# A change to a kernel

A Trainium2 kernel in raw Bass. Each change is traced through the code before it is run; then its result is given, and at the end why.

## The inputs

From the reference program:

~~~python
D_MODEL = 1024
BATCH = 1
SEQ = 512
DEPTH = 2
N_MIXERS = 2
EXPAND = 2
D_INNER = EXPAND * D_MODEL
EPS = 1e-6
HG_DK = 128
HG_HEADS = D_INNER // HG_DK
HG_DV = D_INNER // HG_HEADS
HG_CHUNK = 32
ATT_HEAD_DIM = 128
ATT_HEADS = D_INNER // ATT_HEAD_DIM
DILATED_GROUPS = ((128, 1), (512, 4), (2048, 16))
N_GROUPS = len(DILATED_GROUPS)
ATT_BLOCK = 128
N_BUCKETS = 32
MAX_DISTANCE = 2048
N_A = (DEPTH + 1) // 2
N_B = DEPTH // 2
ATT_IN_COLS = (3 * N_GROUPS + 1) * D_INNER
HG_IN_COLS = 4 * D_INNER
kernel_name = "hgrn2_dilated_swa_interleaved_hybrid"
_drawn_inputs = setup_inputs
def setup_inputs(seed: int = 0) -> dict:
    key = jax.random.key(seed)
    ks = jax.random.split(key, 10)
    f32 = jnp.float32
    x = jax.random.normal(ks[0], (BATCH, SEQ, D_MODEL), f32)
    ln_g = 1.0 + 0.02 * jax.random.normal(ks[1], (DEPTH, D_MODEL), f32)
    hg_w_in = jax.random.normal(ks[2], (N_A, D_MODEL, HG_IN_COLS), f32) * D_MODEL ** -0.5
    hg_lb_logits = 0.1 * jax.random.normal(ks[3], (DEPTH + 1, D_INNER), f32)
    hg_norm_g = 1.0 + 0.02 * jax.random.normal(ks[4], (N_A, D_INNER), f32)
    hg_w_out = jax.random.normal(ks[5], (N_A, D_INNER, D_MODEL), f32) * D_INNER ** -0.5
    att_w_in = jax.random.normal(ks[6], (N_B, D_MODEL, ATT_IN_COLS), f32) * D_MODEL ** -0.5
    att_w_out = jax.random.normal(ks[7], (N_B, D_INNER, D_MODEL), f32) * D_INNER ** -0.5
    rel_bias = 0.2 * jax.random.normal(ks[8], (N_BUCKETS, N_GROUPS * ATT_HEADS), f32)
    final_g = 1.0 + 0.02 * jax.random.normal(ks[9], (D_MODEL,), f32)
    return {"x": x, "ln_g": ln_g, "hg_w_in": hg_w_in, "hg_lb_logits": hg_lb_logits,
            "hg_norm_g": hg_norm_g, "hg_w_out": hg_w_out, "att_w_in": att_w_in,
            "att_w_out": att_w_out, "rel_bias": rel_bias, "final_g": final_g}
def setup_inputs(seed=0):
    import zlib
    import numpy as np
    out = dict(_drawn_inputs(seed))
    spreads = {}
    factors = {}
    for name, (base, spread) in spreads.items():
        noise = np.random.default_rng([zlib.crc32(name.encode()), seed]).standard_normal(out[name].shape)
        drawn = base * np.exp(spread * noise) if base else spread * noise
        out[name] = __import__('jax').numpy.asarray(drawn.astype(out[name].dtype))
    for name, factor in factors.items():
        out[name] = (out[name] * factor).astype(out[name].dtype)
    return out
~~~

## The kernel

This version passes the check below. Parts that the changes do not touch are left out, as marked.

~~~python
import itertools
from contextlib import ExitStack
import numpy as np
import concourse.bass as bass
from concourse import mybir
F32 = mybir.dt.float32
F32R = mybir.dt.float32r
ALU = mybir.AluOpType
ACT = mybir.ActivationFunctionType
AX = mybir.AxisListType
ds = bass.ds
P = 128
S = 512
# ... lines 14 to 17 left out
HQ = 4
NQ = H // HQ
ST = S // P
CH = 32
NC = P // CH
GROUPS = 3
RES = 4
BUCKETS = 32
EPS = 1e-6
QSCALE = float(P) ** -0.5
MASKED = -1e30
LN_MAX = 2.0 ** 63
SLOTS = 4
TW = 1024
BANKS = 3
EXT = 384
class Layer:
    def __init__(self, tile0, event0, value0, per_head, groups):
        self.value0 = value0
        self.per_head, self.groups = per_head, groups
        self.tile0, self.event0 = tile0, event0
        self.pro = 4 * groups
        self.heads = HQ * per_head
        self.T = self.heads + self.pro + 4
        self.EV = self.heads + self.pro + 8
        assert self.T % SLOTS == 0 and self.EV % BANKS == 0 and tile0 % SLOTS == 0
        self.tiles = self.pro + (NQ - 1) * self.T + self.heads + 4
        self.events = self.pro + (NQ - 1) * self.EV + self.heads + 16
    def tile(self, q, n):
        first = self.tile0 + n + (0 if q is None else self.pro)
        off = 0 if q is None else q * self.T
        turn = 0 if q is None else q * (self.T // SLOTS)
        return off + first, first % SLOTS, turn + first // SLOTS
    def event(self, q, n):
        first = self.event0 + n + (0 if q is None else self.pro)
        off = 0 if q is None else q * self.EV
        turn = 0 if q is None else q * (self.EV // BANKS)
        return off + first, first % BANKS, turn + first // BANKS
    def kind(self, n, last):
        if n < self.heads:
            return "head", n // self.per_head, n % self.per_head
        n -= self.heads
        if not last:
            if n < self.pro:
                return "value", n // 4, n % 4
            n -= self.pro
        return "out", 0, n
    def quad_tiles(self, last):
        return self.heads + 4 + (0 if last else self.pro)
HG = Layer(0, 0, 0, 3, 1)
AT = Layer(HG.tiles, HG.events, 3 * NQ * HG.groups, 7, GROUPS)
HG_COLS = (1 * W, 0 * W, 3 * W)
AT_COLS = (0, W, 3 * W, 4 * W, 6 * W, 7 * W, 9 * W)
HG_VALUE = (2 * W,)
AT_VALUE = (2 * W, 5 * W, 8 * W)
IN_LOOP = (2, 0, 1)
F_, Q_, G_ = 0, 1, 2
Q0, K0, Q1, K1, Q2, K2, GA = range(7)
LINKS_HG = 4 * 5
LINKS_AT = 4 * 8
CLASSES = 4
MEM = P // CLASSES
PAIR = P + MEM
STEPS = P // (CLASSES * RES)
TILES = [(0, 0)] + [(b, c) for b in range(1, ST) for c in (b - 1, b)] + [(r, g) for g in (1, 2) for r in range(RES)]
NATURAL = 2 * ST - 1
TURNED = NATURAL + RES
BATCHES = [range(i, min(i + 4, TURNED)) for i in range(0, TURNED, 4)]
def program(nc, x, ln_g, hg_w_in, hg_lb, hg_norm, hg_w_out, at_w_in, at_w_out, rel_bias, final_g,
            consts, classes, relmask, out):
    ctx = ExitStack()
    with ctx:
        def sb(name, shape, dt=F32):
            return ctx.enter_context(nc.sbuf_tensor(name, shape, dt))
        def sem(name):
            return ctx.enter_context(nc.semaphore(name))
        x_v = x.rearrange("(t p) d -> t p d", p=P)
        out_v = out.rearrange("(t p) d -> t p d", p=P)
        w_in = {HG: hg_w_in.rearrange("(k p) n -> p k n", p=P), AT: at_w_in.rearrange("(k p) n -> p k n", p=P)}
# ... lines 97 to 103 stand in the diff
        lb = sb("lb", [P, H])
        ident = sb("ident", [P, P])
        causal = sb("causal", [P, 2, P])
        restart = sb("restart", [P, S])
        ones = sb("ones", [P, P])
        ones_r = sb("ones_r", [P, P], F32R)
        u = {"hi": sb("u_hi", [P, KT, S], F32R), "lo": sb("u_lo", [P, KT, S], F32R)}
        hT = sb("hT", [P, KT, S])
        raw = sb("raw", [P, SLOTS, TW])
        w = {"hi": sb("w_hi", [P, SLOTS, TW], F32R), "lo": sb("w_lo", [P, SLOTS, TW], F32R)}
        y = {"hi": sb("y_hi", [P, HQ, S], F32R), "lo": sb("y_lo", [P, HQ, S], F32R)}
        v_sb = [sb(f"v{g}", [P, ST, S]) for g in range(GROUPS)]
        y_f = sb("y_f", [P, S])
        eg = sb("eg", [P, S])
        sg = sb("sg", [P, S])
        tmp = sb("tmp", [P, 2, S])
        osq_hi, osq_lo = sb("osq_hi", [P, S], F32R), sb("osq_lo", [P, S], F32R)
        osq = {"hi": osq_hi[:, :], "lo": osq_lo[:, :]}
        rstd = sb("rstd", [P, S])
        rows = sb("rows", [P, 10, S])
        ef, fg, kk, lnf, bb, eb, enb, kend, turned_row, sT = [rows[:, i, :] for i in range(10)]
        turned_keys = turned_row[:, 0:(ST - 1) * P].rearrange("p (q n b) -> p q n b", q=NC, n=CH)
        sq_sum = rows[:, 0, :]
        qx = sb("qx", [P, ST, NC + 1, NC, CH])
        aft = sb("aft", [P, S])
        kT = sb("kT", [P, P, ST - 1])
        keys_of = lambda b: kT[:, :, b]
        state = sb("state", [P, ST - 1, P])
        qk = sb("qk", [P, 6, S])
        flat_rows = rows[:, :, :].rearrange("p a b -> p (a b)")
        pT = flat_rows[:, 0:len(TILES) * P].rearrange("p (a b) -> p a b", b=P)
        probs = flat_rows[:, 4 * S:8 * S].rearrange("p (a b) -> p a b", b=2 * P)
        pT_far = flat_rows[:, 0:TURNED * P].rearrange("p (i t n) -> p i t n", i=NC, n=CH)
        bias_n = sb("bias_n", [P, 2 * P])
        bias_r = sb("bias_r", [P, PAIR])
        same_class = sb("same_class", [P, CLASSES])
        def staged(q, group, s):
            if q is None:
                return rows[:, 4 + s if group == 1 else 4 + s if s < 2 else 6 + s, :]
            return rows[:, 8 + s % 2, :] if group == 1 else qk[:, s, :]
        staged_hg = qk[:, 4:6, :]
        stat = sb("stat", [P, 2, 2, ST])
        stat_o = sb("stat_o", [P, 2, 2, ST])
        negm = sb("negm", [P, 2 * ST])
        both = sb("both", [P, 2, 2, ST])
        merge = sb("merge", [P, 2, 2, ST])
        share = sb("share", [P, 2, ST])
        tail = sb("tail", [P, ST, NC + 1])
        undo = sb("undo", [P, ST, NC])
        cols = sb("cols", [P, 16])
        oml = sb("oml", [P, H])
        eps = sb("eps", [P, 1])
        nat = [v_sb[1 + t // 2][:, 2 * (t % 2):2 * (t % 2) + 2, :] for t in range(ST)]
        spare = [qk[:, 4:6, :], rows[:, 8:10, :], qk[:, 4:6, :], rows[:, 8:10, :]]
        prow = probs[:, :, :].rearrange("p a b -> p (a b)")
        qx_flat = qx[:, :, :, :, :].rearrange("p a r j c -> p (a r j c)")
        turned = qx_flat[:, 0:TURNED * P].rearrange("p (j t n) -> p j t n", j=NC, n=CH)
        ext_sb = qk[:, 0:4, :].rearrange("p a b -> p (a b)")[0:H, 0:GROUPS * EXT]
        def q_steps(b, r, j, n):
            at = ((b * (NC + 1) + r) * NC + j) * CH
            return bass.AP(qx_flat.tensor, qx_flat.offset + at, [list(qx_flat.ap[0]), [(NC + 1) * CH, n], [1, CH]])
        relb_sb = bias_n[0:H, 0:GROUPS * BUCKETS]
        fg_bc = v_sb[0][:, 0:2, :].rearrange("p a b -> p (a b)")
        proj = [ctx.enter_context(nc.psum_tensor(f"proj{i}", [P, S], F32)) for i in range(BANKS)]
        inner = [ctx.enter_context(nc.psum_tensor(f"inner{i}", [P, S], F32)) for i in range(5)]
        p_sc, p_kT, p_U, p_O, p_ss = inner
        p_S = inner[0:2]
        p_T = (inner[2], inner[4], inner[1])
        x_loaded = [sem(f"x_loaded{i}") for i in range(ST)]
        const_loaded = [sem(f"const_loaded{i}") for i in range(8)]
        loaded = [sem(f"loaded{i}") for i in range(SLOTS)]
        bank_free = [sem(f"bank_free{i}") for i in range(BANKS)]
        def sems(names):
            return [sem(n) for n in names.split()]
        ones_ready, ones_r_ready, eps_ready, x_T, x_copied = sems("ones_ready ones_r_ready eps_ready x_T x_copied")
        x_squared, x_rstd_step, x_rstd, diag_ready, rstd_spread = sems("x_squared x_rstd_step x_rstd diag_ready rstd_spread")
        param_T, param_ready, lb_step, lb_exp = sems("param_T param_ready lb_step lb_exp")
        gain_T, gain_ready, half_hi_ready, half_w_ready = sems("gain_T gain_ready half_hi_ready half_w_ready")
        ext_ready, ext_stored, bias_stored = sems("ext_ready ext_stored bias_stored")
        sp_met, pool_met = sems("sp_met pool_met")
        hi_ready, w_ready, value_tile_done, proj_done = sems("hi_ready w_ready value_tile_done proj_done")
        raw_hi_ready, raw_ready = sems("raw_hi_ready raw_ready")
        sq_ready, sq_added, feature_sums = sems("sq_ready sq_added feature_sums")
        rcol_step, rcol_ready, rstd_step = sems("rcol_step rcol_ready rstd_step")
        rstd_ready, u_made, u_hi_ready, u_ready = sems("rstd_ready u_made u_hi_ready u_ready")
        link_hg, link_at = sems("link_hg link_at")
        sigf_bounded, sigf_step, sigf_ready = sems("sigf_bounded sigf_step sigf_ready")
        sigma_bounded, sigma_step, sigma_ready = sems("sigma_bounded sigma_step sigma_ready")
# ... lines 192 to 198 stand in the diff
        O_done, y_made, y_hi_ready, y_ready = sems("O_done y_made y_hi_ready y_ready")
        nat_done, res_done, nat_logits = sems("nat_done res_done nat_logits")
        res_logits, nat_probs, res_probs, bias_used = sems("res_logits nat_probs res_probs bias_used")
        stat_a, stat_b, merge_in, merge_exp = sems("stat_a stat_b merge_in merge_exp")
        scaled, T_done, T_even, T_odd = sems("scaled T_done T_even T_odd")
        spread_out = sem("spread_out")
        blocks_turned, pT_moved = sems("blocks_turned pT_moved")
        r_moved = [sem(f"r_moved{s}") for s in range(ST)]
        v_moved = [sem(f"v_moved{s}") for s in range(ST)]
        v_turned = [sem(f"v_turned{i}") for i in range(2)]
        fin_T, fin_base, fin_sq, fin_step, fin_rstd, fin_ready = sems("fin_T fin_base fin_sq fin_step fin_rstd fin_ready")
        fin_gained, fin_scaled = sems("fin_gained fin_scaled")
        bias_loaded = [sem("bias_n_loaded"), sem("bias_r_loaded")]
        out_stored = [sem(f"out_stored{i}") for i in range(2 * ST)]
        def head(q, h):
            return q * HQ + h
        OWN_KEYS = 2
        def by_transfer(last, h):
# ... lines 217 to 222 stand in the diff
            with eng.Fori(0, NQ - 1) as q:
                body(q, False)
            body(NQ - 1, True)
        def wait_turn(eng, met, signal, value):
            eng.wait_ge(signal, value)
            eng.sem_inc(met, 1)
        def wait_emptied(eng, layer, q, e):
            _, bank, before = layer.event(q, e)
            eng.wait_ge(bank_free[bank], before + 1)
        def wait_tile_done(eng, layer, q, n, last):
            if q is None:
                kind, group, part = "value", n // 4, n % 4
                count, e = layer.value0 + 3 * group + part + 1, 4 * group + 3
            else:
                kind, group, part = layer.kind(n, last)
                count = layer.value0 + 3 * layer.groups * (q + 1) + 3 * group + part + 1
                e = {"head": n, "value": layer.heads + 4 * group + 3,
                     "out": layer.heads + (8 if last else layer.pro) + 2 * part + 1}[kind]
            if kind == "value" and part < 3:
                eng.wait_ge(value_tile_done, count)
            else:
                eng.wait_ge(proj_done, layer.event(q, e)[0] + 1)
        def value_bank(layer, q, e):
            first = 0 if q is None else layer.heads
            if layer is AT and q is None and e < ST:
                return inner[e]
            if layer is AT and q is None and e == 2 * ST - 1:
                return inner[ST]
            if layer is HG and q is None and e == ST - 1:
                return inner[0]
            if layer is AT and q is not None and e == first + 2 * ST - 1:
                return inner[0]
            return proj[layer.event(q, e)[1]]
        def final_bank(t, half):
            if t < 2:
                return (inner[0], inner[1], inner[2], inner[4])[2 * t + half]
            if t == 2 and half == 0:
                return inner[3]
            return proj[AT.event(NQ - 1, AT.heads + KT - 4 + 2 * (t - 2) + half)[1]]
        block = ctx.enter_context(nc.Block())
        @block.sync
        def _(sp):
            def tile_source(layer, q, kind, group, part, in_loop):
                if kind == "head":
                    cols = (HG_COLS if layer is HG else AT_COLS)[part]
                    return w_in[layer][:, :, ds(head(q, group) * P + cols, P)], KT
                if kind == "value":
                    col = HG_VALUE[0] if layer is HG else AT_VALUE[IN_LOOP[group] if in_loop else group]
                    return w_in[layer][:, 2 * part:2 * part + 2, ds(q * (HQ * P) + col, HQ * P)], 2
                return w_out[layer][:, ds(q * HQ, HQ), part * 2 * P:(part + 1) * 2 * P], HQ
            def load(slot, source, k):
                sp.dma_start(raw[:, slot, :].rearrange("p (k n) -> p k n", k=k), source).then_inc(loaded[slot], 16)
            def load_after(layer, q, n, last):
                number, slot, _ = layer.tile(q, n)
                ahead = n + SLOTS
                if q is None:
                    where = (None, "value", ahead // 4, ahead % 4) if ahead < layer.pro else \
                        (0, *layer.kind(ahead - layer.pro, False))
                elif ahead < layer.quad_tiles(last):
                    what = layer.kind(ahead, last)
                    where = (q + 1 if what[0] == "value" else q, *what)
                elif not last:
                    where = (q + 1, *layer.kind(ahead - layer.T, False))
                elif layer is HG:
                    where, layer = (None, "value", 0, ahead - layer.quad_tiles(last)), AT
                else:
                    return
                wait_turn(sp, sp_met, w_ready, number + 1)
                load(slot, *tile_source(layer, 0 if where[0] is None else where[0], *where[1:], where[0] is not None))
            def load_x(t):
                sp.dma_start(nat[t].rearrange("p a b -> p (a b)"), x_v[t]).then_inc(x_loaded[t], 16)
            load_x(0)
            sp.dma_start(ident[:, :], consts[:, 0:P]).then_inc(const_loaded[0], 16)
            sp.dma_start(prow[0:16, P:2 * P], ln_g.rearrange("r (h p) -> (r h) p", p=P)).then_inc(const_loaded[3], 16)
            for t in range(1, ST):
                load_x(t)
            for n in range(1, SLOTS):
                load(n, *tile_source(HG, 0, "value", 0, n, False))
            sp.dma_start(prow[0:48, 0:P], hg_lb.rearrange("r (h p) -> (r h) p", p=P)).then_inc(const_loaded[1], 16)
            sp.dma_start(prow[48:64, 0:P], hg_norm.rearrange("r (h p) -> (r h) p", p=P)).then_inc(const_loaded[2], 16)
            sp.dma_start(causal[:, :, :].rearrange("p a b -> p (a b)"), consts[:, P:3 * P]).then_inc(const_loaded[4], 16)
            sp.dma_start(restart[:, :], consts[:, 3 * P:3 * P + S]).then_inc(const_loaded[4], 16)
            sp.dma_start(ext_sb, relmask).then_inc(const_loaded[6], 16)
            sp.dma_start(same_class[:, :], classes).then_inc(const_loaded[7], 16)
            with nc.allow_non_contiguous_dma("bias table with the heads on partitions"):
                sp.dma_start(relb_sb, rel_bias.rearrange("b (g h) -> h (b g)", g=GROUPS)).then_inc(const_loaded[5], 16)
            for layer in (HG, AT):
                for n in range(layer.pro):
                    load_after(layer, None, n, False)
# ... lines 312 to 317 stand in the diff
            own = [i for i in range(2 * ST) if i != 2 * ST - 2]
            for n, i in enumerate(own):
                sp.wait_ge(fin_ready, n + 1)
                sp.dma_start(out_v[i // 2, :, (i % 2) * S:(i % 2 + 1) * S], nat[i // 2][:, i % 2, :])\
                    .then_inc(out_stored[i], 16)
            for s in out_stored:
                sp.wait_ge(s, 16)
            sp.wait_ge(ext_stored, 16)
        @block.gpsimd
        def _(pool):
            nc.gpsimd.memset(ones[:, :], 1.0).then_inc(ones_ready, 1)
            def load_bias(g):
                pool.dma_start(bias_n[:, :], bias_dram[ds(g, 1), :, 0:2 * P].rearrange("a p n -> p (a n)"))\
                    .then_inc(bias_loaded[0], 16)
                pool.dma_start(bias_r[:, :], bias_dram[ds(g, 1), :, 2 * P:2 * P + PAIR].rearrange("a p n -> p (a n)"))\
                    .then_inc(bias_loaded[1], 16)
            pool.wait_ge(const_loaded[5], 16)
            pool.wait_ge(const_loaded[6], 16)
            def turn_chunks(q):
                for s in (1, 3):
                    _, bank, filled = HG.event(q, s + (0 if q is None else HG.heads))
                    wait_turn(pool, pool_met, bank_free[bank], filled + 1)
                    for c in range(NC):
                        pool.dma_start(v_sb[0][c * CH:(c + 1) * CH, s, :],
                                       staged_hg[(NC - 1 - c) * CH:(NC - c) * CH, s // 2, :]).then_inc(v_turned[s // 2], 16)
            runs = list(bias_runs())
            for n, (g, bucket, first, count) in enumerate(runs):
                if n == len(runs) // 2:
                    turn_chunks(None)
                run = slice(g * EXT + first, g * EXT + first + count)
                ins = nc.gpsimd.tensor_scalar(ext_sb[:, run], ext_sb[:, run],
                                              relb_sb[:, bucket * GROUPS + g:bucket * GROUPS + g + 1], None, ALU.add)
# ... lines 350 to 360 stand in the diff
                        move_keys(q, h)
                if not last:
                    turn_chunks(q)
            quads(pool, hg_body)
            pool.wait_ge(ext_ready, 1)
            pool.dma_start(ext_dram.rearrange("g h e -> h g e"),
                           ext_sb.rearrange("h (g e) -> h g e", g=GROUPS)).then_inc(ext_stored, 16)
            pool.wait_ge(ext_stored, 16)
            pool.dma_start(bias_dram[:, :, 0:2 * P], bass.AP(ext_dram.tensor, P - 1, [[EXT, H], [-1, P], [1, 2 * P]]))\
                .then_inc(bias_stored, 16)
            for c in range(CLASSES):
                own = slice(c * MEM, (c + 1) * MEM)
                pool.dma_start(bias_dram[:, own, 2 * P:3 * P],
                               bass.AP(ext_dram.tensor, H * EXT + 2 * P - 1 - c, [[EXT, H], [-CLASSES, MEM], [1, P]]))\
                    .then_inc(bias_stored, 16)
                pool.dma_start(bias_dram[:, own, 3 * P:3 * P + MEM],
                               bass.AP(ext_dram.tensor, 2 * H * EXT + 2 * P - 1, [[EXT, H], [-1, MEM], [1, MEM]]))\
                    .then_inc(bias_stored, 16)
            pool.wait_ge(bias_stored, 16 * (1 + 2 * CLASSES))
            load_bias(0)
            def move_classes(q, steps):
                for s in steps:
                    _, bank, filled = AT.event(q, (2 * ST if q is None else AT.heads) + s)
                    wait_turn(pool, pool_met, bank_free[bank], filled + 1)
                    for c in range(CLASSES):
                        for r in range(RES):
                            own = c * MEM + s * STEPS
                            pool.dma_start(v_sb[2][own:own + STEPS, r, :],
                                           staged(q, 2, s)[c * RES + r::CLASSES * RES, :]).then_inc(v_moved[s], 16)
            def move_residues(q):
                for s in range(ST):
                    _, bank, filled = AT.event(q, ST + s if q is None else AT.heads + 2 * ST + s)
                    wait_turn(pool, pool_met, bank_free[bank], filled + 1)
                    for r in range(RES):
                        pool.dma_start(v_sb[1][s * MEM:(s + 1) * MEM, r, :], staged(q, 1, s)[r::RES, :])\
                            .then_inc(r_moved[s], 16)
            move_residues(None)
            move_classes(None, range(ST))
            def move_blocks(q, h):
                wait_turn(pool, pool_met, blocks_turned, q * HQ + h + 1)
                for i in range(NC):
                    for j in range(NC):
                        pool.dma_start(pT_far[j * CH:(j + 1) * CH, i, :, :], turned[i * CH:(i + 1) * CH, j, :, :])\
                            .then_inc(pT_moved, 16)
            def body(q, last):
                for h in range(HQ):
                    g = head(q, h)
                    if h:
                        move_blocks(q, h - 1)
                    if not (last and h == HQ - 1):
                        wait_turn(pool, pool_met, bias_used, 2 * g + 2)
                        load_bias(g + 1)
                if not last:
                    move_blocks(q, HQ - 1)
                    wait_turn(pool, pool_met, O_done, H + head(q, HQ - 1) + 1)
                    move_classes(q, range(2))
                    move_residues(q)
                    move_classes(q, range(2, ST))
            quads(pool, body)
        @block.tensor
        def _(pe):
            def split_matmuls(bank, stationary, moving, first, last):
                ins = None
                for n, (a, b) in enumerate((("hi", "hi"), ("hi", "lo"), ("lo", "hi"))):
                    ins = nc.tensor.matmul(bank[:, :], stationary(a), moving(b),
                                           start=(first and n == 0), stop=(last and n == 2))
                return ins
            def head_tile(layer, q, n, half, first=False):
                number, slot, _ = layer.tile(q, n)
                _, bank, before = layer.event(q, n)
                if half == 0:
                    pe.wait_ge(w_ready, number + 1)
                    pe.wait_ge(bank_free[bank], before)
# ... lines 434 to 487 left out
            def out_column(layer, q, tile, event, c, heads):
# ... lines 489 to 492 left out
                for k in heads:
                    if c == 0:
                        pe.wait_ge(y_ready, (0 if layer is HG else H) + head(q, k) + 1)
# ... lines 496 to 545 left out
            for _ in range(13):
                nc.tensor.matmul(proj[2][:, 0:P], ones[:, :], ones[:, :], start=True, stop=True)
            pe.wait_ge(const_loaded[0], 16)
            def idle_products(n):
                for _ in range(n):
                    nc.tensor.matmul(proj[2][:, 0:P], ones[:, :], ones[:, :], start=True, stop=True)
            def x_transposes(half, t):
                n = ST * half + t
                if half == 0:
                    pe.wait_ge(x_loaded[t], 16)
                if n >= 3:
                    pe.wait_ge(x_copied, n - 2)
                for i in range(4):
                    ins = nc.tensor.transpose(inner[1 + n % 3][:, i * P:(i + 1) * P],
                                              nat[t][:, half, i * P:(i + 1) * P], ident[:, :])
                ins.then_inc(x_T, 1)
            x_transposes(0, 0)
            pe.wait_ge(const_loaded[3], 16)
            nc.tensor.transpose(p_ss[:, 64:80], prow[0:16, P:2 * P], ident[0:16, 0:16]).then_inc(gain_T, 1)
            idle_products(8)
            x_transposes(0, 1)
            value_step(HG, 0, 0, 0)
            value_step(HG, 0, 1, 0)
            x_transposes(0, 2)
            value_step(HG, 0, 0, 1)
            value_step(HG, 0, 1, 1)
            x_transposes(0, 3)
            value_step(HG, 0, 0, 2)
            value_step(HG, 0, 1, 2)
            x_transposes(1, 0)
            value_step(HG, 0, 0, 3)
            value_step(HG, 0, 1, 3)
            x_transposes(1, 1)
            for s in range(ST):
                value_step(HG, 0, 2, s)
                if s % 2 == 0:
                    x_transposes(1, 2 + s // 2)
            pe.wait_ge(diag_ready, 1)
            nc.tensor.matmul(p_ss[:, :], ones[:, :], y_f[:, :], start=True, stop=True).then_inc(rstd_spread, 1)
            for k in (3, 4):
                for s in range(ST):
                    value_step(HG, 0, k, s)
            for i in (1, 2):
                pe.wait_ge(const_loaded[i], 16)
            pe.wait_ge(x_copied, 2 * ST)
            nc.tensor.transpose(inner[1][:, 0:64], prow[0:64, 0:P], ident[0:64, 0:64]).then_inc(param_T, 1)
            for k in (5, 6, 7):
                for s in range(ST):
                    value_step(HG, 0, k, s)
            pe.wait_ge(ones_r_ready, 1)
            def strip(b, c):
                p = NC - 1 - c if b % 2 else c
                return slice(p * CH, (p + 1) * CH)
            def scores(g, transfer):
                pe.wait_ge(keys_ready, g + 1)
                for b in range(ST):
                    for c in range(NC):
                        own = strip(b, c)
                        to = p_sc[own, b * P + c * CH:(b + 1) * P].rearrange("p (j c) -> p j c", c=CH)
                        ins = nc.tensor.matmul(to, aft[:, b * P + c * CH:b * P + (c + 1) * CH],
                                               q_steps(b, 0, c, NC - c), start=True, stop=True)
                ins.then_inc(scores_done, 1)
                if transfer:
                    return
                pe.wait_ge(kend_ready, g + 1)
                for c in range(NC):
                    nc.tensor.matmul(p_kT[strip(1, c), P:2 * P], kend[:, P + c * CH:P + (c + 1) * CH], ident[:, :],
                                     start=True, stop=True)
                for b in range(0, ST - 1, 2):
                    ins = nc.tensor.transpose(p_kT[:, b * P:(b + 1) * P], kend[:, b * P:(b + 1) * P], ident[:, :])
                ins.then_inc(kT_done, 1)
            def updates(g, h, transfer):
                if h == 0:
# ... lines 619 to 625 stand in the diff
                    ins = nc.tensor.matmul(p_U[:, b * P:(b + 1) * P], keys_of(b), v_sb[0][:, b, h * P:(h + 1) * P],
                                           start=True, stop=True)
                ins.then_inc(U_done, 1)
            def outputs(g, h):
                pe.wait_ge(q_ready, g + 1)
                pe.wait_ge(sT_ready, g + 1)
                pe.wait_ge(state_ready, g + 1)
                for b in range(ST):
                    s = slice(b * P, (b + 1) * P)
                    ins = nc.tensor.matmul(p_O[:, s], v_sb[0][:, b, h * P:(h + 1) * P], sT[:, s],
                                           start=True, stop=(b == 0))
                    if b:
                        ins = nc.tensor.matmul(p_O[:, s].rearrange("p (j c) -> p j c", c=CH), state[:, b - 1, :],
                                               q_steps(b, 1, 0, NC), start=False, stop=True)
                ins.then_inc(O_done, 1)
            def norm_sum(g):
                pe.wait_ge(osq_ready, g + 1)
                nc.tensor.matmul(p_ss[:, :], ones_r[:, :], osq["hi"], start=True, stop=False)
                nc.tensor.matmul(p_ss[:, :], ones_r[:, :], osq["lo"], start=False, stop=True).then_inc(osum_done, 1)
            def recurrence(g, h, half, transfer):
                late = 1 if transfer else 0
                if half == 0:
                    scores(g, transfer)
                elif half == 1 + late:
                    updates(g, h, transfer)
                elif half == 2 + late:
                    outputs(g, h)
                elif half == 3 + late:
                    norm_sum(g)
            def hg_body(q, last):
                for h in range(HQ):
                    for half in range(2 * HG.per_head):
                        head_tile(HG, q, HG.per_head * h + half // 2, half % 2, first=(h == 0 and half < 2))
                        if h:
                            recurrence(head(q, h - 1), h - 1, half, by_transfer(last, h - 1))
                for half in range(KT):
                    if last:
                        out_column(HG, q, HG.heads + half // 2, HG.heads + half, half, range(HQ - 1))
                    else:
                        values(HG, q, 0, half // 2, half % 2)
                    recurrence(head(q, HQ - 1), HQ - 1, half, by_transfer(last, HQ - 1))
                out_projection(HG, q, last)
            quads(pe, hg_body)
            for k in range(KT):
                if k == KT - 1:
                    feature_sum()
                for s in range(ST):
                    if k or s >= 2:
                        value_step(AT, 0, k, s)
            for k in range(KT):
                for s in range(ST):
                    value_step(AT, 1, k, s)
            for s in range(ST):
                for half in range(2):
                    values(AT, None, 2, s, half)
            def natural_logits(q, h):
                wait_emptied(pe, AT, q, 7 * h + K0)
                for b in range(ST):
                    lo = max(b - 1, 0) * P
                    n = (b + 1) * P - lo
                    bank = p_S[b // 2]
                    at = (b % 2) * 2 * P
                    if b == 0:
                        ins = nc.tensor.matmul(bank[:, at:at + n], qk[:, 0, 0:P], qk[:, 1, 0:P], start=True, stop=True)
                    for j in range(NC if b else 0):
                        own, seen = slice(j * CH, (j + 1) * CH), P + CH
                        ins = nc.tensor.matmul(bank[own, at + j * CH:at + j * CH + seen],
                                               qk[:, 0, b * P + j * CH:b * P + (j + 1) * CH],
                                               qk[:, 1, lo + j * CH:lo + j * CH + seen], start=True, stop=True)
                    if b % 2:
                        ins.then_inc(nat_done, 1)
            def residue_logits(g, q, h):
                wait_emptied(pe, AT, q, 7 * h + K2)
# ... lines 699 to 722 left out
            def attend(g, q, h, by_transposes):
# ... lines 724 to 729 left out
                def tiles(first, n):
                    if by_transposes or first >= TURNED:
                        return pT[:, first:first + n, :].rearrange("p t (i n) -> p t i n", n=CH)
                    return pT_far[:, :, first:first + n, :].rearrange("p i t n -> p t i n")
                if h == 0:
                    for moved in r_moved:
                        pe.wait_ge(moved, (g // HQ + 1) * 16 * RES)
                    for moved in v_moved:
                        pe.wait_ge(moved, (g // HQ + 1) * 16 * CLASSES * RES)
                by_class = p_O[:, :].rearrange("p (m c r) -> p r c m", c=CLASSES, r=RES)
                for c in range(ST):
                    n = 2 if c < ST - 1 else 1
                    nc.tensor.matmul(p_O[:, c * P:(c + n) * P].rearrange("p (t i n) -> p t i n", t=n, n=CH),
# ... lines 743 to 757 left out
            def at_body(q, last):
                for h in range(HQ):
                    for half in range(2 * AT.per_head):
                        head_tile(AT, q, AT.per_head * h + half // 2, half % 2)
                        if h:
                            attention(head(q, h - 1), q, h - 1, half - 1, last)
                        if half == 2 * K1:
                            natural_logits(q, h)
                        elif half == 2 * GA and h == 0:
                            residue_logits(head(q, h), q, h)
                for half in range(KT if last else 2 * AT.pro):
                    if last:
                        out_column(AT, q, AT.heads + half // 2, AT.heads + half, half, range(HQ - 1))
                        attention(head(q, HQ - 1), q, HQ - 1, half - 1, last)
                    else:
                        if half == 2 * (2 * ST - 1):
                            pe.wait_ge(res_logits, head(q, HQ - 1) + 1)
                        values(AT, q, half // 8, half // 2 % 4, half % 2)
                        attention(head(q, HQ - 1), q, HQ - 1, half - 1, last)
# ... lines 777 to 779 left out
        def _(act):
            def split_hi(layer, q, n, last):
                number, slot, use = layer.tile(q, n)
                if layer is AT and last and n + SLOTS >= layer.quad_tiles(True):
# ... lines 784 to 787 left out
            def copy_values(layer, q, group, e):
# ... lines 789 to 796 left out
                to = v_sb[group][:, s, :]
                if layer is HG and s % 2:
                    to = staged_hg[:, s // 2, :]
                    if q is not None:
                        act.wait_ge(v_turned[s // 2], (q + 1) * 16 * NC)
                nc.scalar.activation(to, value_bank(layer, q, e)[:, :], ACT.Copy,
# ... lines 803 to 916 left out
            def kT_copy(g):
                act.wait_ge(kT_done, own_keys(g))
                nc.scalar.activation(kT[:, :, :].rearrange("p n b -> p b n"),
# ... lines 920 to 939 left out
            def hg_body(q, last):
                for h in range(HQ):
                    g, before = head(q, h), head(q, h - 1) if h else None
                    late, soon = h and by_transfer(last, h - 1), h and not by_transfer(last, h - 1)
# ... lines 944 to 975 left out
                    if h == HQ - 1 and not by_transfer(last, h):
                        kT_copy(g)
                    sigmoid(g)
                g = head(q, HQ - 1)
                square(g, by_transfer(last, HQ - 1))
# ... lines 981 to 1040 left out
            def at_body(q, last):
                for h in range(HQ):
                    g, before = head(q, h), head(q, h - 1) if h else None
# ... lines 1044 to 1081 left out
                g = head(q, HQ - 1)
# ... lines 1083 to 1123 left out
        def _(dve):
            def split_lo(layer, q, n, last):
                if layer is AT and last and n + SLOTS >= layer.quad_tiles(True):
                    return
                number, slot, _ = layer.tile(q, n)
                dve.wait_ge(hi_ready, number + SLOTS + 1)
# ... lines 1130 to 1275 left out
            def turn_keys(g):
                dve.wait_ge(kend_ready, g + 1)
                blocks = kend.rearrange("p (b q n) -> p b q n", q=NC, n=CH)
                nc.vector.transpose(turned_keys[:, :, :, 0:ST - 1:2].rearrange("p q n b -> p b q n"), blocks[:, 0:ST - 1:2, :, :])
                last_first = bass.AP(turned_keys.tensor, turned_keys.offset + (NC - 1) * (ST - 1) * CH + 1,
                                     [list(turned_keys.ap[0]), [-(ST - 1) * CH, NC], [ST - 1, CH]])
                nc.vector.transpose(last_first, blocks[:, 1, :, :]).then_inc(keys_turned, 1)
            def decays(link, q, h, g, low_before, transfer):
                number, bank, _ = HG.event(q, 3 * h + Q_)
                chunk = lambda t: t[:, :].rearrange("p (b j c) -> p b j c", b=ST, j=NC)
                A = chunk(eb)[:, :, :, CH - 1:CH]
                dve.wait_ge(proj_done, number + 1)
                dve.wait_ge(eb_ready, 2 * g + 2)
                grown = undo[:, :, :].unsqueeze(3).broadcast_to([P, ST, NC, CH])
# ... lines 1290 to 1298 left out
                nc.vector.tensor_tensor(chunk(aft), chunk(aft), A.broadcast_to([P, ST, NC, CH]), ALU.mult)
                link(nc.vector.tensor_tensor(qstep(2), qx[:, :, 1, 1:NC, :],
                                             A[:, :, 0:NC - 1, :].broadcast_to([P, ST, NC - 1, CH]), ALU.mult))
                nc.vector.tensor_tensor(tail[:, :, 1:2], tail[:, :, 2:3], A[:, :, 1, :], ALU.mult)
                nc.vector.tensor_tensor(qstep(3), qx[:, :, 2, 2:NC, :],
                                        A[:, :, 0:NC - 2, :].broadcast_to([P, ST, NC - 2, CH]), ALU.mult)\
# ... lines 1305 to 1307 left out
                nc.vector.tensor_tensor(chunk(kend), chunk(aft),
                                        tail[:, :, 1:NC + 1].unsqueeze(3).broadcast_to([P, ST, NC, CH]), ALU.mult)\
# ... lines 1310 to 1312 left out
                nc.vector.tensor_tensor(qstep(4), qx[:, :, 3, 3:NC, :],
                                        A[:, :, 0:NC - 3, :].broadcast_to([P, ST, NC - 3, CH]), ALU.mult)\
# ... lines 1315 to 1368 left out
            def hg_body(q, last):
# ... lines 1370 to 1375 left out
                for h in range(HQ):
                    g, before = head(q, h), head(q, h - 1) if h else None
                    late, soon = h and by_transfer(last, h - 1), h and not by_transfer(last, h - 1)
# ... lines 1379 to 1392 left out
                    decays(link, q, h, g, soon, by_transfer(last, h))
# ... lines 1394 to 1400 left out
                g = head(q, HQ - 1)
# ... lines 1402 to 1409 left out
                osq_low(g, by_transfer(last, HQ - 1))
# ... lines 1411 to 1486 left out
            def turn_blocks(g):
                dve.wait_ge(scaled, 2 * g + 2)
                for first, source in ((0, probs[:, 0:1, 0:P]), (1, probs[:, 1:ST, :].rearrange("p b (t n) -> p (b t) n", n=P)),
                                      (NATURAL, probs[:, ST:2 * ST, 0:P])):
                    count = source.shape[1]
                    ins = nc.vector.transpose(turned[:, :, first:first + count, :].rearrange("p j t n -> p t j n"),
                                              source.rearrange("p t (j n) -> p t j n", n=CH))
# ... lines 1494 to 1502 left out
            def at_body(q, last):
# ... lines 1504 to 1509 left out
                for h in range(HQ):
                    g, before = head(q, h), head(q, h - 1) if h else None
                    for i in range(7):
                        if i == K1 and h == 0:
                            for moved in r_moved:
                                dve.wait_ge(moved, (q + 1) * 16 * RES)
                            for moved in v_moved[0:2]:
                                dve.wait_ge(moved, (q + 1) * 16 * CLASSES * RES)
# ... lines 1518 to 1537 left out
                g = head(q, HQ - 1)
# ... lines 1539 to 1606 left out
def shape_constants():
# ... lines 1608 to 1610 left out
    consts[:, 2 * P:3 * P] = consts[:, P:2 * P].reshape(NC, CH, P)[::-1].reshape(P, P)
    consts[:, 3 * P:] = (np.arange(S) % CH != 0)
# ... lines 1613 to 1619 left out
def kernel(**inputs):
# ... lines 1621 to 1631 left out
    args = [nc.dram_tensor(n, v.shape, F32, kind="ExternalInput").ap() for n, v in arrays.items()]
    out = nc.dram_tensor("out", (S, D), F32, kind="ExternalOutput").ap()
# ... lines 1634 to 1636 left out
~~~

## The check

Each version is built for the chip and then run in the instruction-level simulator with its race detector on. The run must end, and the outputs must be finite and agree with the reference within bounds. A version can fail by a data race, a semaphore race, a deadlock, NaN or inf, wrong values, a read of memory that it has not written, or a refusal by the build. The simulator fills memory that was never written with NaN and refuses most reads of bytes that still belong to an earlier tile.

## Change 1, to the kernel above

~~~diff
--- before.py
+++ after.py
@@ -97,7 +97,6 @@
         w_out = {HG: hg_w_out.rearrange("(k p) n -> p k n", p=P), AT: at_w_out.rearrange("(k p) n -> p k n", p=P)}
         ext_dram = nc.dram_tensor("ext_rows", [GROUPS, H, EXT], F32, kind="Internal").ap()
         bias_dram = nc.dram_tensor("bias_tiles", [H, P, 4 * P], F32, kind="Internal").ap()
-        keys_dram = nc.dram_tensor("turned_keys", [P, NC, (ST - 1) * CH], F32, kind="Internal").ap()
         nat_dram = nc.dram_tensor("natural_stats", [2, S], F32, kind="Internal").ap()
         res_dram = nc.dram_tensor("residue_stats", [2, S], F32, kind="Internal").ap()
         param = sb("param", [P, 80])
@@ -192,7 +191,7 @@
         f_ready, lnf_ready, b_ready, eb_ready = sems("f_ready lnf_ready b_ready eb_ready")
         q_ready, keys_ready, scores_done, sT_ready = sems("q_ready keys_ready scores_done sT_ready")
         kend_ready = sem("kend_ready")
-        keys_turned, keys_stored, keys_loaded = sems("keys_turned keys_stored keys_loaded")
+        keys_turned, keys_low, keys_high = sems("keys_turned keys_low keys_high")
         kT_done, kT_ready, U_done, state_ready = sems("kT_done kT_ready U_done state_ready")
         squared, osq_hi_ready, osq_ready = sems("squared osq_hi_ready osq_ready")
         osum_done, orstd_step, orstd_ready = sems("osum_done orstd_step orstd_ready")
@@ -217,6 +216,11 @@
             return not (last and h >= HQ - OWN_KEYS)
         def square_of(transfer):
             return tmp[:, 0, :] if transfer else enb[:, :]
+        def move_strips(eng, to, moved):
+            for c in to:
+                for i in range(NC):
+                    eng.dma_start(kT[c * CH:(c + 1) * CH, i * CH:(i + 1) * CH, :],
+                                  turned_keys[i * CH:(i + 1) * CH, c, :, :]).then_inc(moved, 16)
         def own_keys(g):
             return g - (H - OWN_KEYS) + 1
         def quads(eng, body):
@@ -312,6 +316,10 @@
                 def body(q, last):
                     for n in range(layer.quad_tiles(last)):
                         load_after(layer, q, n, last)
+                        h = (n - SLOTS) // HG.per_head
+                        if layer is HG and n - SLOTS == h * HG.per_head and h < HQ and by_transfer(last, h):
+                            wait_turn(sp, sp_met, keys_turned, head(q, h) + 1)
+                            move_strips(sp, range(NC // 2, NC), keys_high)
                 quads(sp, body)
             sp.wait_ge(O_done, 2 * H)
             sp.dma_start(fg_bc, final_g.rearrange("(a d) -> a d", a=1).broadcast_to([P, D])).then_inc(const_loaded[0], 16)
@@ -350,11 +358,7 @@
             ins.then_inc(ext_ready, 1)
             def move_keys(q, h):
                 wait_turn(pool, pool_met, keys_turned, head(q, h) + 1)
-                pool.dma_start(keys_dram, turned_keys.rearrange("p q n b -> p q (n b)")).then_inc(keys_stored, 16)
-                wait_turn(pool, pool_met, keys_stored, 16 * (head(q, h) + 1))
-                for c in range(NC):
-                    pool.dma_start(kT[c * CH:(c + 1) * CH, :, :].rearrange("t (i n) b -> t i (n b)", i=NC),
-                                   keys_dram[:, c, :].rearrange("(i t) n -> t i n", t=CH)).then_inc(keys_loaded, 16)
+                move_strips(pool, range(NC // 2), keys_low)
             def hg_body(q, last):
                 for h in range(HQ):
                     if by_transfer(last, h):
@@ -619,7 +623,8 @@
                     for turned in v_turned:
                         pe.wait_ge(turned, (g // HQ + 1) * 16 * NC)
                 if transfer:
-                    pe.wait_ge(keys_loaded, 16 * NC * (g + 1))
+                    pe.wait_ge(keys_low, 8 * NC * NC * (g + 1))
+                    pe.wait_ge(keys_high, 8 * NC * NC * (g + 1))
                 else:
                     pe.wait_ge(kT_ready, own_keys(g))
                 for b in range(ST - 1):
~~~

### Trace

1. Hunks in the diff's order.
- DRAM tensor `keys_dram` goes.
- `keys_stored, keys_loaded` become `keys_low, keys_high`.
- New `move_strips(eng, to, moved)`: SBUF-to-SBUF DMAs from `turned_keys` (a view of `rows[:, 8, :]`) into `kT`, each adding 16 to `moved`.
- SP's quad loop gains a test on `n`, a `wait_turn` on `keys_turned`, and `move_strips` for strips 2 and 3 on `keys_high`.
- Pool's `move_keys` loses the DRAM store, the `keys_stored` wait and the loads. It keeps the `keys_turned` wait and moves strips 0 and 1 on `keys_low`.
- PE's `updates` waits `keys_low` and `keys_high` at `8 * NC * NC * (g + 1)` instead of `keys_loaded`.

2. Do the bytes land in the same places? The old path put `turned_keys[i*32+t, c, n, b]` into `keys_dram` and from there into `kT[c*32+t, i*32+n, b]`. The new DMA pairs `kT[c*32:(c+1)*32, i*32:(i+1)*32, :]` with `turned_keys[i*32:(i+1)*32, c, :, :]`. Both sides are [32, 32, 3], partitions come from dim 0, and the element mapping is the same. For c=2, i=1, partitions 32 to 63 feed `kT` partitions 64 to 95, columns 32 to 63. The transfer has no cast, so SP may issue it. Mapping and operands are sound.

3. Are the intended counts right? Two strips times four blocks is 8 DMAs, or 128 per head. `8 * NC * NC` = 8·16 = 128. With H = 16 and `OWN_KEYS = 2`, transfers run for g = 0 to 13, and the last target is 1792. The constants agree provided each engine calls `move_strips` exactly once per transferred head.

4. Which waits left with the removed block? The `keys_stored` wait ordered the DRAM write before the DRAM read; with no DRAM hop there is nothing to order. `turn_keys(g+1)` must not overwrite `turned_keys` before head g's moves have read it. The old code had only PE's `keys_loaded` wait after the kT loads, so protection passed through PE and `U_done`. PE now waits on both halves, so the intended moves keep that path. The DVE lines that carry it are left out.

5. Can SP's new wait starve the weight stream? At n = 4+3h, `load_after(n)` has already loaded tile 3h+8. PE calls `updates(g)` at half 2 of the next head, between the halves of tile 3h+4. Reusing the slot for tile 3h+8 requires tile 3h+4 to be done, which is after `updates(g)`, and `updates(g)` is after `keys_turned`. So no engine needs tile 3h+9 before SP is released. For h=3, n=13, the value tiles 12 to 15 are loaded as well. The intended stops make no cycle.

6. Does the SP test fire only at those stops? The lines are `h = (n - SLOTS) // HG.per_head` and `if layer is HG and n - SLOTS == h * HG.per_head and h < HQ and by_transfer(last, h):`. With SLOTS 4 and `per_head` 3:
- n=0: -4//3 = -2, and -2·3 = -6 differs from -4; no.
- n=1: -3//3 = -1, and -1·3 = -3 equals n - SLOTS; h = -1 is below HQ.
- n=2: -2//3 = -1, -3 differs from -2; no. n=3 also fails.
- n=4, 7, 10, 13: h = 0, 1, 2, 3, as intended.
- n=16: h=4 is refused by `h < HQ`; n=19 likewise.

`by_transfer(last, -1)` returns `not (last and -1 >= 2)`, which is True in every quad. No line bounds h from below, so n=1 fires.

7. What does the extra trip do in quad 0? `head(0, -1) + 1` = 0·4 - 1 + 1 = 0. The wait is `keys_turned >= 0` and is met at once. SP reached it after `load_after` waited for `w_ready` of tile n=1 (number 4+1, value 6). It then issues 8 DMAs reading all four partition blocks of `turned_keys` for c = 2 and 3 and writing `kT` partitions 64 to 127, adding 128 to `keys_high`. Head 0's keys are not turned yet: `turn_keys(0)` waits `kend_ready >= 1`.

8. Does anything order those reads against `turn_keys(0)`? `turn_keys` shows only `dve.wait_ge(kend_ready, g + 1)` before its two transposes into the same bytes. `keys_high` is waited on only in PE's `updates`, and `updates(0)` comes after `keys_turned` by design, since Pool's moves of `keys_low` need it. So no completion of the stray DMAs reaches DVE before it writes. The stray reads and the DVE writes are unordered: a data race.

9. Could SP's order save the `kT` side? At n=4 SP waits for `keys_turned >= 1` and issues head 0's 8 DMAs into the same `kT` bytes. Nothing waits for the first 8. The Trainium skill's DMA page says two DMAs on one queue are not ordered in their writes and only the full completion semaphore orders them. This is a second unordered pair.

10. And PE's wait? For g=0 it wants `keys_high >= 128`, which the stray DMAs alone supply. PE may then read strips 2 and 3 of `kT` before the true moves land, and different increments can meet that wait. In quad 1, n=1 waits `keys_turned >= 4` and moves head 3 once more, so the surplus grows by 128 per quad. That is a semaphore fault too, met later.

11. Is the stray source unwritten as well? `spare` also aliases `rows[:, 8:10, :]`, and its use stands in left-out lines. Whether row 8 holds defined bytes by then is not settled here.

12. Ranking. The stray trip at n=1 is certain in every build. Its first conflict shown by printed lines is the unordered SP read of `turned_keys` against DVE's `turn_keys(0)`; next are the two `kT` writes, then the ambiguous `keys_high` wait and PE's early read. A read of never-written row 8 could precede them but is not shown. The forecast is a failure by data race.

Verdict before the run: it fails with a data race (chance of passing: 4 in 100).

### Result

The version failed with a data race.

~~~text
RaceCondition: Single-core race (core 0)
WRITE(rows) without proper synchronization with prior op READ(rows) that updates keys_high to 16, but this WRITE only waited on keys_high >= 0. The prior op is SDMA packets on HWDGE queue of SP (qSPDynamicHW) engines 0,1,2,3,4,5,6,7,8,9,10,11,12,13,14,15 (#22 on engine 0).
Prior Instruction I-111 :  SP DMACopy out=[dt.float32@kT_set+24576:[[384, 32], [1, 96]]] in=[dt.float32@rows_set+4288:[[5120, 32], [1, 96]]] queue=qSPDynamicHW mode=Copy oob_is_err=True cce_op=AluOpType.bypass single_packet=False ant_dge_precooked=False  update:S[keys_high]+=16
Current Instruction I-7916 : DVE StreamTranspose wait:S[kend_ready]>=R[DVE_tmp_7866] out=[dt.float32@rows_set+4096:[[5120, 128], [2, 2], [3, 128]]] in=[dt.float32@rows_set+3584:[[5120, 128], [256, 2], [1, 128]]] 
~~~

## Trying a fix

Steps 6 to 8 found this: I-111 is the stray move at n=1, with h = -1; offset 24576 = 64·384 and 4288 = 8·512 + 2·96 identify c=2, i=0. DVE's I-7916 is `turn_keys`. A lower bound on h must remove the trip.

~~~diff
--- before.py
+++ after.py
@@ -318,5 +318,5 @@
                         load_after(layer, q, n, last)
                         h = (n - SLOTS) // HG.per_head
-                        if layer is HG and n - SLOTS == h * HG.per_head and h < HQ and by_transfer(last, h):
+                        if layer is HG and n - SLOTS == h * HG.per_head and 0 <= h < HQ and by_transfer(last, h):
                             wait_turn(sp, sp_met, keys_turned, head(q, h) + 1)
                             move_strips(sp, range(NC // 2, NC), keys_high)
~~~

With `0 <= h`, SP stops only at n = 4, 7, 10 and 13, or 4 and 7 in the last quad. Each transferred head then adds exactly 128 to `keys_high`, matching PE's target. The remaining risks were hidden until now: a DVE step in left-out lines may need tile 3h+9 before `keys_turned`, or the path back through `U_done` may not cover SP's reads. The old path needed the same return order, so a pass is likely. Chance of passing: 86 in 100.

The patched version passed the check.

The run confirms that `0 <= h < HQ` ends the failure, and that the risks named in the forecast, which rest on left-out lines, do not show in the simulator; the patched version was not run on a chip. The patch cures the fault, adds no order between intended moves and gives up no part of the change. Testing `n >= SLOTS` in the same condition would also do.

## Why change 1 failed

A compute engine's overwrite must be ordered after the completion of an earlier DMA read of the same bytes; the code and the message give this rule. Before the change, Pool moved keys only for a head in `range(HQ)`, behind that head's `keys_turned`, and PE waited on `keys_loaded`.

A chip could be harmed too (not run): the surplus on `keys_high` lets PE's wait pass before head 0's own upper strips have landed. By the Trainium skill's DMA page, only the full completion count of those moves shows that.

The trace in hindsight. The forecast was right. Step 6 decided it by evaluating the floor division at n=1; steps 7 and 8 reached the reported pair.

The patched version's pass in the simulator bears out steps 2, 3 and 5: mapping, 128 per head, no cycle from the intended stops. It lacks the doubled `kT` writes and the surplus on `keys_high` from steps 9 and 10, since the extra trip is gone.

Step 4 left the DVE order through PE to left-out lines; the pass, with the race detector on, reports no race there. Step 11 left open whether row 8 was written by then.

To carry over. When an added test picks loop trips by floor division of an offset index, evaluate it below the offset too: a negative quotient can satisfy the equality and the upper bound, and so issue an extra DMA with a wait that is already met.
